# A change to a kernel

A Trainium2 kernel in raw Bass. Each change is traced through the code before it is run; then its result is given, and at the end why.

## The inputs

From the reference program:

~~~python
D_MODEL = 1024
BATCH = 1
SEQ = 256
DEPTH = 2
GRID_W = 64
CTX_LEN = 256
EPS = 1e-6
N_MOD = 6
MLA_HEADS = 4
Q_LORA = 256
KV_LORA = 128
QK_NOPE = 64
QK_ROPE = 32
V_HEAD = 64
MLA_WIDTH = MLA_HEADS * V_HEAD
MLA_SCALE = (QK_NOPE + QK_ROPE) ** -0.5
ROPE_THETA = 10000.0
Q_BLOCK = 128
SC_WIDTH = 256
SC_KERNEL = 3
SSD_HEADS = 8
SSD_HEAD_DIM = 64
SSD_WIDTH = SSD_HEADS * SSD_HEAD_DIM
SSD_GROUPS = 2
SSD_STATE = 64
SSD_CONV = 3
SSD_CHUNK = 128
SSD_GN = SSD_GROUPS * SSD_STATE
SSD_XBC = SSD_WIDTH + 2 * SSD_GN
D_MIX = MLA_WIDTH + SC_WIDTH + SSD_WIDTH
IN_MLA = Q_LORA + KV_LORA + QK_ROPE
IN_SC = 3 * SC_WIDTH
IN_SSD = SSD_WIDTH + SSD_XBC + 2 * SSD_HEADS
D_IN = IN_MLA + IN_SC + IN_SSD
D_FF = 4 * D_MODEL
HEAD_DIM = 64
PLE_DIM = 256
BLOCK = 128
N_MIXERS = 3
LN_EPS = 1e-5
DEEPNORM_ALPHA = (2 * DEPTH) ** 0.25
DEEPNORM_BETA = (8 * DEPTH) ** -0.25
A_GROUPS = ((128, 1), (512, 4), (2048, 16))
A_HEADS = D_MODEL // HEAD_DIM
A_WIDTH = A_HEADS * HEAD_DIM
def setup_inputs(seed=0):
    out = dict(first_inputs(seed))
    for name, value in second_inputs(seed + 1).items():
        if name != "x":
            out[name + "_2"] = value
    return out
def setup_inputs(seed=0):
    import zlib
    import numpy as np
    out = dict(_drawn_inputs(seed))
    spreads = {}
    factors = {'ctx': 4.209,
     'mla_q_norm': 8.0,
     'w_uq': 3.072,
     'mla_kv_norm': 8.0,
     'ssd_conv_b': 8.0,
     'ssd_d': 30.777,
     'b_sinks_2': 8.0,
     'ssd_a_log': 7.032,
     'ssd_dt_bias': 2.987,
     'ssd_norm': 3.229}
    for name, (base, spread) in spreads.items():
        noise = np.random.default_rng([zlib.crc32(name.encode()), seed]).standard_normal(out[name].shape)
        drawn = base * np.exp(spread * noise) if base else spread * noise
        out[name] = jnp.asarray(drawn.astype(out[name].dtype))
    for name, factor in factors.items():
        out[name] = (out[name] * factor).astype(out[name].dtype)
    return out
~~~

## The kernel

This version passes the check below. Parts that the changes do not touch are left out, as marked.

~~~python
import math
import numpy as np
import concourse.bass as bass
from concourse import mybir
F32 = mybir.dt.float32
F32R = mybir.dt.float32r
ALU = mybir.AluOpType
ACT = mybir.ActivationFunctionType
AX = mybir.AxisListType
P = 128
D = 1024
KC = D // P
SEQ = 256
T = 2 * SEQ
CTX = (0, SEQ)
X = (SEQ, T)
ALL = (0, T)
LAYERS = 2
EPS = 1e-6
LN_EPS = 1e-5
ALPHA = (2 * LAYERS) ** 0.25
MLA_HEADS, NOPE, ROPE, VH = 4, 64, 32, 64
QK = NOPE + ROPE
MLA_SCALE = QK ** -0.5
Q_LORA, KV_LORA = 256, 128
SSD_HEADS, STATE = 8, 64
CHUNKS = T // P
D_FF = 4 * D
COL_KV, COL_GB, COL_GC, COL_VAL, COL_Z, COL_XBC, COL_DT = 256, 416, 672, 928, 1184, 1696, 2464
D_IN = 2480
NEG = -1e30
HEAD = 64
HEADS = 16
# ... lines 34 to 39 stand in the diff
for _name, _n in (("b_mod", 48), ("g_pre_mix", 8), ("g_post_mix", 8), ("g_pre_ffn", 8), ("g_post_ffn", 8),
                  ("ssd_norm", 4), ("mla_q_norm", 2), ("mla_kv_norm", 1), ("sc_conv_w", 6), ("ssd_conv_w", 18),
                  ("ssd_conv_b", 6)):
    VEC[_name] = (_at, _n)
    _at += _n
VEC_ROWS = _at
# ... lines 46 to 52 stand in the diff
    freq = 1.0 / (np.float32(10000.0) ** (np.arange(0, HEAD, 2, dtype=np.float32) / np.float32(HEAD)))
    ang = (np.arange(SEQ, dtype=np.float32)[None, :] * freq.astype(np.float32)[:, None]).astype(np.float32)
    sign = np.where((i % HEAD) < HEAD // 2, -1.0, 1.0)[:, None]
    out["rope"] = np.stack([np.cos(ang)[i % 32], np.sin(ang)[i % 32] * sign], 1).astype(np.float32)
    half = ROPE // 2
    inv = np.float32(10000.0) ** (-np.arange(0, half, 2, dtype=np.float32) / np.float32(half))
    t = np.arange(SEQ)
    a_r = ((t // 64).astype(np.float32)[None, :] * inv[:, None]).astype(np.float32)
    a_c = ((t % 64).astype(np.float32)[None, :] * inv[:, None]).astype(np.float32)
    ang = np.concatenate([a_r, a_r, a_c, a_c], 0)
    sgn = np.where((np.arange(32) // 8) % 2 == 0, -1.0, 1.0)[:, None]
    axial = np.zeros((P, 2, SEQ), np.float32)
    axial[64:96, 0] = np.cos(ang)
    axial[64:96, 1] = np.sin(ang) * sgn
    out["axial"] = axial
    s, u = i[:, None], i[None, :]
    out["tri"] = np.stack([(s <= u), (s >= u)], 1).astype(np.float32)
    out["tri_neg"] = np.stack([np.where(s <= u, 0, NEG), np.where(s >= u, 0, NEG)], 1).astype(np.float32)
    last = np.zeros((P, 2, P), np.float32)
    last[P - 1, 0] = 1
    last[0, 1] = 1
    out["last"] = last
    sel = np.zeros((48, 16, P), np.float32)
    for h in range(16):
# ... lines 77 to 106 left out
class Waits:
    def __init__(self, engine):
        self.engine, self.reached = engine, {}
    def wait_ge(self, signal, value):
        if value > self.reached.get(signal.name, 0):
            self.reached[signal.name] = value
            self.engine.wait_ge(signal.sem, value)
class Unit:
    def __init__(self, kind, loads, n, key, id, blocks, x, t=None):
        self.kind, self.loads, self.n, self.key, self.id = kind, loads, n, key, id
        self.blocks, self.x, self.t = blocks, x, t
        self.first_half_done = False
def build(nc, A, out, counts):
    signals = {}
    def signal(name):
        signals[name] = Signal(name, nc.alloc_semaphore(name), None if counts is None else counts[name])
# ... lines 123 to 274 left out
    def region(start, items):
        made = []
        for name, shape, *dt in items:
            made.append(at(name, shape, start, *dt))
            start += size(shape)
        assert start <= end, (items[-1][0], start, end)
# ... lines 281 to 297 left out
    modT = [place(f"modT{i}", [P, 48, 2]) for i in range(LAYERS)]
# ... lines 299 to 303 left out
    dt_bias = place("dt_bias_sb", [P, LAYERS, 16])
    a_log = place("a_log_sb", [P, LAYERS, 16])
    d_skip = place("d_skip_sb", [P, LAYERS, 4])
    sinks = place("sinks_sb", [P, HEADS])
# ... lines 308 to 314 left out
    (vrow,), _ = region(R5, [("vrow", [P, 3, P])])
# ... lines 316 to 335 left out
    (XP0, XP1, TP), o = region(o, [("XP0", [P, 2, 258]), ("XP1", [P, 2, 258]), ("TP", [P, 2, 2, 258])])
    (Sin, ST, XTK), o = region(U0, [("Sin", [P, 4, 512]), ("ST", [P, 4, 512]), ("XTK", [P, 4, 640])])
    CST = at("CST", [P, T], R5 + 10 * size([P, T]), F32R)
    (FH, FL), _ = region(R5, [("FH", [P, KC, T], F32R), ("FL", [P, KC, T], F32R)])
    (R320, R321, FQ0, FQ1), _ = region(R5 + 2 * size([P, KC, T]), [(n, [P, T]) for n in ("R320", "R321", "FQ0", "FQ1")])
    XP, CV, PR, PT = [XP0, XP1], [CV0, CV1], [PR0, PR1], [PT0, PT1]
    MM_, Ce, ec, Bd = [M0, M1], [Ce0, Ce1], [ec0, ec1], [Bd0, Bd1]
    XN, H32, SQ, R32, FQ = [XN0, XN1, XN2, XN3], [H320, H321], [SQ0, SQ1], [R320, R321], [FQ0, FQ1]
    (HA, LA_, YH, YL), o = region(R3, [("HA", [P, KC, SEQ], F32R), ("LA2", [P, KC, SEQ], F32R), ("YH", [P, KC, SEQ], F32R), ("YL", [P, KC, SEQ], F32R)])
    (mask_a, mask_b, ptok), o = region(o, [("mask_a_sb", [P, 1152]), ("mask_b_sb", [P, 384]), ("ptok", [P, 2, LAYERS, 256])])
    (SH0, SH1, RR0, RR1, YA0, YA1, A0), o = region(o, [(n, [P, SEQ]) for n in ("SH0", "SH1", "RR0", "RR1")] + [("YA0", [P, 2, SEQ]), ("YA1", [P, 2, SEQ]), ("APT", [P, 1152])])
    APT = A0
    (PH, PL_), _ = region(o, [("PH", [P, 2, SEQ], F32R), ("PLo", [P, 2, SEQ], F32R)])
    (AP0, AP1), o = region(o, [("AP0", [P, 1152]), ("AP1", [P, 1152])])
    (AZ0, AZ1), o = region(o, [("AZ0", [P, 2, SEQ]), ("AZ1", [P, 2, SEQ])])
    S0 = o
    (AQ0, AQ1, AK0, AK1, AV0, AV1), o = region(o, [(n, [P, 3, 2, SEQ]) for n in ("AQ0", "AQ1", "AK0", "AK1", "AV0", "AV1")])
    (V32, PJ, SQ8, YO0, YO1), _ = region(S0, [("V32", [P, KC, SEQ]), ("PJ", [P, KC, SEQ]), ("SQ8", [P, KC, SEQ])] + [(f"YO{i}", [P, D]) for i in (0, 1)])
    YO = [YO0, YO1]
    SH, RR, YA, AP_, AZ, AQ, AK, AV = [SH0, SH1], [RR0, RR1], [YA0, YA1], [AP0, AP1], [AZ0, AZ1], [AQ0, AQ1], [AK0, AK1], [AV0, AV1]
    banks = [nc.alloc_psum_tensor(f"bank{i}", [P, 512], F32).ap() for i in range(4)]
    wide = nc.alloc_psum_tensor("bank45", [P, 1024], F32).ap()
    banks += [wide[:, 0:512], wide[:, 512:1024]]
    banks += [nc.alloc_psum_tensor(f"bank{i}", [P, 512], F32).ap() for i in (6, 7)]
# ... lines 360 to 366 stand in the diff
    small_w_in = nc.alloc_semaphore("small_w_in")
    masks_in = nc.alloc_semaphore("masks_in")
    stored = nc.alloc_semaphore("stored")
    units, steps = [], []
    def fm(w, rows, col, n, blocks, kind, key, x, t, between=None):
        src = w[rows:rows + D, col:col + n].rearrange("(k p) n -> p k n", p=P)
        u = Unit(kind, [(0, 8 * n, src)], n, key, len(units), blocks, x, t)
        units.append(u)
        unit_steps(u, between)
    def unit_steps(u, between):
        if between:
            u.first_half_done = True
            steps.append(("first_half", u))
            between()
        steps.append(("unit", u))
    def proj_unit(i, part, between=None):
        pw = A["ple_w_proj_2"][i]
        loads = [(512 * h, 512, pw[:, 512 * part + 256 * h:512 * part + 256 * h + 256].rearrange("(k p) n -> p k n", p=P)) for h in (0, 1)]
        u = Unit("proj", loads, 256, (i, part), len(units), None, ("p2", i))
        units.append(u)
        unit_steps(u, between)
    def mod_units(l, a, b):
        for i in range(a, b):
            fm(A["w_mod"][l], 0, 256 * i, 256, [(0, 256)], "mod", (l, i), None, None)
    two = [(0, P), (P, P)]
    def w_in_units(l):
        t1 = ALL if l == 0 else X
        w, x = A["w_in"][l], ("h", l, "mix")
        fm(w, 0, COL_KV, 160, [(0, P), (P, 32)], "win", (l, "kv"), x, [ALL] * 2)
        fm(w, 0, 0, 256, two, "win", (l, "q"), x, [t1] * 2)
        fm(w, 0, COL_XBC + 512, 272, two + [(256, 16)], "win", (l, "bc"), x, [ALL] * 3)
        fm(w, 0, COL_XBC, 256, two, "win", (l, "xs0"), x, [ALL] * 2)
        steps.append(("mla_norm", l))
        fm(w, 0, COL_XBC + 256, 256, two, "win", (l, "xs1"), x, [ALL] * 2)
        steps.append(("ssd_dt", l))
        fm(w, 0, COL_GC, 256, two, "win", (l, "gc"), x, [t1] * 2)
        fm(w, 0, COL_VAL, 256, two, "win", (l, "val"), x, [t1] * 2)
        steps.append(("ssd_cs", l))
        fm(w, 0, COL_GB, 256, two, "win", (l, "gb"), x, [t1] * 2)
        fm(w, 0, COL_Z, 256, two, "win", (l, "z0"), x, [t1] * 2)
        steps.append(("short_conv", l))
        fm(w, 0, COL_Z + 256, 256, two, "win", (l, "z1"), x, [t1] * 2)
# ... lines 409 to 422 left out
    for l in range(LAYERS):
# ... lines 424 to 452 left out
        for i in range(4):
            fm(A["w_out"][l], 0, 256 * i, 256, two, "wout", (l, i), ("y", l), [t1] * 2)
# ... lines 455 to 460 left out
        for g in range(4):
            for i in range(4):
                fm(A["w_ff1"][l], 0, g * D + 256 * i, 256, two, "ff1", (l, g, i), ("h", l, "ffn"), [t1] * 2)
                filler(1, (l + 1, 8))
            for i in range(4):
                fm(A["w_ff2"][l], g * D, 256 * i, 256, two, "ff2", (l, g, i), ("f", l, g), [t1] * 2)
# ... lines 467 to 472 left out
    aw = A["a_w_in_2"][0]
# ... lines 474 to 480 left out
    for i in range(LAYERS):
        x = ("x2", i)
        if i == 0:
            for hq in range(4):
                us = [(3 * g * D + off + 256 * hq, "a" + what, g) for g in range(3) for what, off in (("q", 0), ("k", D))]
                us += [(9 * D + 256 * hq, "az", 0)] + [(3 * g * D + 2 * D + 256 * hq, "av", g) for g in range(3)]
                for n, (col, kind, g) in enumerate(us):
                    fm(aw, 0, col, 256, two, kind, (i, hq, g), x, seq2)
# ... lines 489 to 492 left out
        else:
            src = A["b_w_in_2"][0]
            fm(src, 0, D, 256, [(0, P), (P, P)], "bkv", (i, 0), x, seq2)
            for hq in range(4):
                fm(src, 0, 256 * hq, 256, two, "aq", (i, hq, 0), x, seq2, att2_step if hq > 0 else None)
                if hq > 0:
                    att2_step()
                fm(src, 0, D + 256 + 256 * hq, 256, two, "az", (i, hq, 0), x, seq2, att2_step)
# ... lines 501 to 504 left out
        for j in range(4):
            fm(A["a_w_out_2" if i == 0 else "b_w_out_2"][0], 0, 256 * j, 256, two, "out2", (i, j), ("y2", i), seq2,
# ... lines 507 to 512 left out
        for j in range(4):
            fm(A["ple_w_gate_2"][i], 0, 256 * j, 256, two, "gate", (i, j), ("g2", i), seq2)
    steps.append(("out",))
    slot_due = [0] * RAW_SLOTS
    for u in units:
        slot_due[u.id % RAW_SLOTS] += 16 * len(u.loads)
        u.raw_due = slot_due[u.id % RAW_SLOTS]
# ... lines 520 to 522 left out
    last_win = {u.key[0]: u.id for u in units if u.kind == "win"}
    mla_last = {l: (l, MLA_HEADS - 1, 1) for l in range(LAYERS)}
# ... lines 525 to 528 left out
    def half_size(u):
        return 2 * u.n if u.kind == "proj" else 4 * u.n
    def segs(t):
        return [(s, slice(SEQ * s, SEQ * s + SEQ)) for s in (0, 1) if t[0] <= SEQ * s < t[1]]
    def vec(l, name, j=0, n=None):
        a, m = VEC[name]
# ... lines 535 to 540 left out
    def t_of(l):
        return ALL if l == 0 else X
    def x_parts(u):
        kind = u.x[0]
        if kind in ("h", "y"):
            return HH, HL
        if kind == "f":
            return FH, FL
        if kind == "p2":
            return PH, PL_
        return parts2(kind, u.x[1])
    def parts2(kind, i):
        return (HA, LA_) if (kind == "y2") == (i == 1) else (YH, YL)
    block = nc.Block()
    ctx_block = block.__enter__()
    @ctx_block.sync
    def _(engine):
        sp = Waits(engine)
        def load(dst, src, s):
            nc.sync.dma_start(dst, src).then_inc(s, 16)
        for j in range(2):
            load(xtok[:, j, :], A["ctx"][0, j * P:(j + 1) * P, :], x_in)
            load(xtok[:, 2 + j, :], A["x"][0, j * P:(j + 1) * P, :], x_in)
        def constant_tables():
# ... lines 565 to 570 stand in the diff
        for u in units:
            if u.id == RAW_SLOTS:
                constant_tables()
                small_weights(0)
            if u.id >= RAW_SLOTS:
                sp.wait_ge(s_lo_ready, s_lo_ready.at(2 * (u.id - RAW_SLOTS) + 1))
            for off, width, src in u.loads:
                dst = raw[u.id % RAW_SLOTS][:, off:off + width].rearrange("p (k n) -> p k n", n=u.n)
                load(dst, src, raw_in[u.id % RAW_SLOTS])
            if u.kind == "win" and u.key == (1, "kv"):
                sp.wait_ge(s_mla_v, s_mla_v.at((0, 3)))
                small_weights(1)
            if u.kind == "aq" and u.key == (0, 0, 0):
                sp.wait_ge(s_parts2, s_parts2.at((0, KC - 1)))
                load(mask_a, A["k_mask_a"], masks_in)
                load(mask_b, A["k_mask_b"], masks_in)
                for i in range(LAYERS):
                    load(ptok[:, :, i, :], A["p_2"][i, 0].rearrange("(a p) n -> p a n", p=P), masks_in)
        for j in range(2):
            sp.wait_ge(s_out_rows, s_out_rows.at((j, 1)))
            load(out[0, j * P:(j + 1) * P, :], YO[j], stored)
        engine.wait_ge(stored, 32)
    @ctx_block.tensor
    def _(engine):
        pe = Waits(engine)
        readers = [()] * 8
        def acquire(b, *read_by):
            for signal, key in readers[b]:
                pe.wait_ge(signal, signal.at(key))
            readers[b] = read_by
            return banks[b]
        gemm_turn = [0]
        def next_bank(tag, *read_by):
            gemm_turn[0] += 1
            bank_of[tag] = gemm_turn[0] % 3
            return acquire(gemm_turn[0] % 3, *read_by)
        def block_readers(u, bi):
            if u.kind == "win":
                return ((s_val if u.key[1] == "val" else s_u_out, u.key + (bi,)),)
            if u.kind in ("aq", "ak"):
# ... lines 611 to 613 left out
            signal = {"wout": s_y_copy, "ff1": s_relu, "ff2": s_f_add, "av": s_v2, "az": s_z2, "gate": s_sg, "out2": s_v32}[u.kind]
# ... lines 615 to 628 left out
        def unit(u, halves=(0, 1)):
            if u.kind == "mod":
                b = next_bank((u.id, 0), (s_mod_row, u.key))
                pe.wait_ge(s_cs, s_cs.at(0))
                for half in (0, 1):
                    s = (2 * u.id + half) % HALF_SLOTS
                    pe.wait_ge(s_lo_ready, s_lo_ready.at(2 * u.id + half))
# ... lines 636 to 640 left out
                    ins.then_inc(*s_gemm.tick(("half", 2 * u.id + half), ("blk", u.id, half)))
# ... lines 642 to 644 left out
            if u.kind == "proj":
                xh, xl = x_parts(u)
                for half in halves:
                    s = (2 * u.id + half) % HALF_SLOTS
                    pe.wait_ge(s_lo_ready, s_lo_ready.at(2 * u.id + half))
                    for j in range(2):
                        m = 4 * u.key[1] + 2 * half + j
                        b = next_bank((u.id, 2 * half + j), (s_pj, (u.key[0], m)))
# ... lines 653 to 656 left out
                        keys = [("blk", u.id, 2 * half + j)] + ([("half", 2 * u.id + half)] if j == 1 else [])
# ... lines 658 to 661 left out
            for half in halves:
                s = (2 * u.id + half) % HALF_SLOTS
                pe.wait_ge(s_lo_ready, s_lo_ready.at(2 * u.id + half))
                for bi, (c0, m) in enumerate(u.blocks):
                    t = u.t[bi]
                    token_major = u.kind == "av" or (u.kind == "bkv" and bi == 1)
                    if half == 0:
                        if token_major and u.kind == "bkv":
                            open_[bi] = tuple(next_bank((u.id, 1 + tt), *block_readers(u, 1 + tt)) for tt in (0, 1))
                        else:
                            open_[bi] = next_bank((u.id, bi), *block_readers(u, bi))
                    b = open_[bi]
                    for kk in range(4):
# ... lines 675 to 677 left out
                        if u.kind == "av":
# ... lines 679 to 697 left out
                    if bi == len(u.blocks) - 1:
                        keys.append(("half", 2 * u.id + half))
                    if half == 1:
                        keys.append(("blk", u.id, bi))
                    if keys:
                        ins.then_inc(*s_gemm.tick(*keys))
        def init():
            engine.wait_ge(vec_in, 16 * (1 + len(VEC2)))
            rows(2)
        def rows(i):
            n = VEC_ROWS if i < 2 else VEC2_ROWS
            b = next_bank(("vec", i), (s_vt, i))
            nc.tensor.transpose(b[:, 0:n], vrow[0:n, i, :], ident[0:n, 0:n]).then_inc(*s_init_t.tick(("vec", i)))
        def init_x():
            engine.wait_ge(rows_in, 16 * LAYERS * len(VEC))
            rows(0)
            rows(1)
            engine.wait_ge(x_in, 64)
# ... lines 716 to 720 left out
        def total(summed, key, src, n, ready, ready_key, read_by):
            b = acquire(7, read_by)
            pe.wait_ge(ready, ready.at(ready_key))
            nc.tensor.matmul(b[:, 0:n], ones, src, start=True, stop=True).then_inc(*summed.tick(key))
# ... lines 725 to 734 left out
        def mla_proj(l):
            t = t_of(l)
            n = t[1] - t[0]
            engine.wait_ge(small_w_in, 32 * (l + 1))
# ... lines 739 to 873 left out
        def att2(ih):
# ... lines 875 to 882 left out
            for g in range(G):
                pe.wait_ge(s_rope2, s_rope2.at((i, h // 4, g, "aq", blk)))
# ... lines 885 to 893 left out
        def att2_turn(ih, batches):
# ... lines 895 to 903 left out
            for n in batches:
                b = acquire(6 if n % 2 == 0 else 7, (s_pt2, (ih, n)))
                for o, src in dst:
                    if o // 512 == n:
                        ins = nc.tensor.transpose(b[:, o % 512:o % 512 + P], p_[:, src:src + P], ident)
# ... lines 909 to 937 left out
        def p_split(i):
            engine.wait_ge(masks_in, 64)
# ... lines 940 to 942 left out
                    ins = nc.tensor.transpose(b[:, k * SEQ + j * P:k * SEQ + (j + 1) * P], ptok[:, j, i, k * P:(k + 1) * P], ident)
            ins.then_inc(*s_p_t.tick(i))
        def out_step():
            for j in range(2):
                for k in range(KC):
                    if k % 4 == 0:
                        b = acquire(3 + k // 4, (s_out_rows, (j, k // 4)))
                    pe.wait_ge(s_x2_new, s_x2_new.at((1, k)))
                    ins = nc.tensor.transpose(b[:, (k % 4) * P:(k % 4) * P + P], XT[:, k, SEQ + j * P:SEQ + (j + 1) * P], ident)
                    if k % 4 == 3:
                        ins.then_inc(*s_out_t.tick((j, k // 4)))
        for st in steps:
            kind, args = st[0], st[1:]
            if kind == "unit":
                unit(args[0], (1,) if args[0].first_half_done else (0, 1))
            elif kind == "first_half":
                unit(args[0], (0,))
            elif kind == "init":
                init()
            elif kind == "init_x":
                init_x()
            elif kind == "mod_flush":
                mod_flush()
            elif kind == "norm_sum":
# ... lines 967 to 973 stand in the diff
                mla_norm(*args)
            elif kind == "mla_proj":
                mla_proj(*args)
            elif kind == "mla_att":
                mla_att(*args)
            elif kind == "ssd_dt":
                ssd_dt(*args)
            elif kind == "ssd_cs":
                ssd_cs(*args)
            elif kind == "ssd_tok":
                ssd_tok(*args)
            elif kind == "ssd_g":
                ssd_g(*args)
            elif kind == "ssd_state":
                ssd_state(*args)
            elif kind == "ssd_head":
                ssd_head(*args)
            elif kind == "ssd_out":
                ssd_out(*args)
            elif kind == "att2":
                newest, next_, oldest = args
                if oldest:
                    att2_pv(oldest)
                if next_:
                    att2_turn(next_, (0,))
                if newest:
                    att2(newest)
                if next_ and next_[0] == 0:
                    att2_turn(next_, (1, 2))
            elif kind == "p_split":
                p_split(*args)
            elif kind == "ln_sum":
                ln_sum(*args)
            elif kind == "ln":
                ln(*args)
            elif kind == "out":
                out_step()
    @ctx_block.scalar
    def _(engine):
        act = Waits(engine)
        nc.scalar.dma_start(ident, A["k_ident"]).then_inc(vec_in, 16)
        for name, (r, m) in VEC2.items():
            src = {"c": A["c"][0], "c_ctx": A["c_ctx"]}.get(name)
# ... lines 1017 to 1022 stand in the diff
        def splits(upto):
            while split_at[0] <= min(upto, N_HALF - 1):
                h = split_at[0]
                u = units[h // 2]
                if h % 2 == 0:
                    engine.wait_ge(raw_in[u.id % RAW_SLOTS], u.raw_due)
                if h >= HALF_SLOTS:
                    act.wait_ge(s_gemm, s_gemm.at(("half", h - HALF_SLOTS)))
                n = half_size(u)
                f(whi[h % HALF_SLOTS][:, 0:n], raw[u.id % RAW_SLOTS][:, (h % 2) * n:(h % 2) * n + n], ACT.Copy)\
                    .then_inc(*s_hi_ready.tick(h))
                split_at[0] += 1
        late = []
        def run_late():
            while late:
                late.pop(0)()
                act.wait_ge(*so_far())
        def bank(u, bi):
            act.wait_ge(s_gemm, s_gemm.at(("blk", u.id, bi)))
            return banks[bank_of[(u.id, bi)]]
        def square_y(l, which, m):
            t = t_of(l)
            if which == "mix":
                act.wait_ge(s_y_copy, s_y_copy.at((l, m // 2, m % 2)))
            else:
                act.wait_ge(s_f_add, s_f_add.at((l, 3, m // 2, m % 2)))
            if m >= 2:
                act.wait_ge(s_acc, s_acc.at(("p", l, which, m - 2)))
            f(SQ[m % 2][:, t[0]:t[1]], YM[:, m, t[0]:t[1]], ACT.Square, scale=2 * D ** -0.5).then_inc(*s_sq.tick(("p", l, which, m)))
# ... lines 1052 to 1058 stand in the diff
            kind = u.kind
            if kind == "mod":
                n = mod_no[u.key]
                if n >= 2:
                    act.wait_ge(s_mod_col, s_mod_col.at(mods[n - 2]))
                act.wait_ge(s_gemm, s_gemm.at(("blk", u.id, 1)))
                f(mrow[n % 2][0:4, :], banks[bank_of[(u.id, 0)]][0:4, 0:256], ACT.Copy).then_inc(*s_mod_row.tick(u.key))
            elif kind == "win":
                l, part = u.key
                if part == "val":
                    return
                for bi, (c0, m) in enumerate(u.blocks):
                    b = bank(u, bi)
                    t = u.t[bi]
                    ps = b[0:m, 0:t[1] - t[0]]
                    key = s_u_out.tick
                    if part == "kv" and bi == 0:
                        f(CK, ps, ACT.Copy).then_inc(*key(u.key + (bi,)))
                    elif part == "kv":
                        f(KR[64:96, :], ps, ACT.Copy).then_inc(*key(u.key + (bi,)))
                    elif part in ("q", "gc", "gb"):
                        dst = {"q": QC, "gc": GC, "gb": GB}[part]
                        f(dst[:, bi, t[0]:t[1]], ps, ACT.Copy).then_inc(*key(u.key + (bi,)))
                    elif part in ("z0", "z1"):
# ... lines 1083 to 1122 left out
            elif kind in ("aq", "ak") or kind == "bkv":
# ... lines 1124 to 1133 left out
                if kind == "bkv":
                    for tt in (0, 1):
                        b = bank(u, 1)
                        b = banks[bank_of[(u.id, 1 + tt)]]
                        src = b[:, 0:P].rearrange("p (h d) -> p h d", h=2)
                        for dup in (0, 1):
                            ins = f(AV[0][:, 0:2, tt, 64 * dup:64 * dup + 64], src, ACT.Copy)
                        ins.then_inc(*s_vb2.tick(tt))
            elif kind == "av":
# ... lines 1143 to 1153 left out
            elif kind == "proj":
                i, part = u.key
                for n in range(4):
                    if n == 2:
                        splits(2 * u.id + 3)
# ... lines 1159 to 1192 left out
        def half_root(summed, key, src, dst, eps):
            act.wait_ge(summed, summed.at(key))
            f(dst, src, ACT.Abs_reciprocal_sqrt, bias=eps_c[:, eps:eps + 1]).then_inc(*s_rs.tick(key))
# ... lines 1196 to 1265 left out
        def ssd_dt(l):
            act.wait_ge(s_ab, s_ab.at(l))
            f(EX, AB, ACT.Exp, scale=-1.0).then_inc(*s_ex.tick(l))
            f(AA[:, 0, :], a_log[:, l, :], ACT.Exp).then_inc(*s_aa.tick(l))
# ... lines 1270 to 1326 left out
        def att2(ih):
# ... lines 1328 to 1331 left out
            for j, (a, n) in enumerate(((0, G * P), (G * P, G * SEQ))):
# ... lines 1333 to 1335 left out
                if i == 1:
                    f(small[:, c + 8 + j:c + 9 + j], sinks[:, h:h + 1], ACT.Exp, bias=small[:, c + 2 + j:c + 3 + j])\
# ... lines 1338 to 1344 left out
            for n in range((G * 384 + 511) // 512):
                w = min(512, G * 384 - 512 * n)
                act.wait_ge(s_t2, s_t2.at((ih, n)))
                f(APT[:, 512 * n:512 * n + w], banks[6 if n % 2 == 0 else 7][:, 0:w], ACT.Copy).then_inc(*s_pt2.tick((ih, n)))
        def att2_y(ih):
            i, h = ih
            if h % 4 == 3:
                act.wait_ge(s_ya, s_ya.at(ih))
                for b in (0, 1):
                    k = 2 * (h // 4) + b
                    f(parts2("y2", i)[0][:, k, :], YA[(h // 4) % 2][:, b, :], ACT.Copy).then_inc(*s_y2_hi.tick((i, k)))
        act.wait_ge(s_ones, s_ones.at(1))
        for st in steps:
            kind, args = st[0], st[1:]
            act.wait_ge(*so_far())
            if kind == "unit":
                unit(args[0])
            elif kind == "init":
                init()
            elif kind == "init_x":
                init_x()
            elif kind == "silu_c":
                silu_c()
            elif kind == "norm_sum":
# ... lines 1369 to 1375 stand in the diff
            elif kind == "post":
                post(*args)
            elif kind == "mla_norm":
                mla_norm(*args)
            elif kind == "mla_proj":
                mla_proj(*args)
            elif kind == "mla_att":
                mla_att(*args)
            elif kind == "ssd_dt":
                ssd_dt(*args)
            elif kind == "ssd_cs":
                ssd_cs(*args)
            elif kind == "ssd_tok":
                ssd_tok(*args)
            elif kind == "ssd_g":
                ssd_g(*args)
            elif kind == "ssd_state":
                ssd_state(*args)
            elif kind == "ssd_head":
                ssd_head(*args)
            elif kind == "ssd_out":
                ssd_out(*args)
            elif kind == "y_split":
                y_split(*args)
# ... lines 1400 to 1435 left out
    def _(engine):
        dve = Waits(engine)
# ... lines 1438 to 1440 left out
        def splits(upto):
            while split_at[0] <= min(upto, N_HALF - 1):
                h = split_at[0]
                u = units[h // 2]
                dve.wait_ge(s_hi_ready, s_hi_ready.at(h))
                n = half_size(u)
                v.tensor_tensor(wlo[h % HALF_SLOTS][:, 0:n], raw[u.id % RAW_SLOTS][:, (h % 2) * n:(h % 2) * n + n],
                                whi[h % HALF_SLOTS][:, 0:n].bitcast(F32), ALU.subtract).then_inc(*s_lo_ready.tick(h))
                split_at[0] += 1
        late = []
        def run_late():
            while late:
                late.pop(0)()
                dve.wait_ge(*so_far())
        def chain(ins):
            ins.then_inc(*s_dve_chain.tick(s_dve_chain.n))
            dve.wait_ge(*so_far())
        def bank(u, bi):
            dve.wait_ge(s_gemm, s_gemm.at(("blk", u.id, bi)))
            return banks[bank_of[(u.id, bi)]]
        def rest(dst, src, hi, ready):
            v.tensor_tensor(dst, src, hi.bitcast(F32), ALU.subtract).then_inc(*ready)
        def add_square(key, k, sl):
            dve.wait_ge(s_sq, s_sq.at(key + (k,)))
            if k == 0:
                ins = v.tensor_copy(ACC[:, sl], SQ[0][:, sl])
            else:
                dve.wait_ge(s_acc, s_acc.at(key + (k - 1,)))
                ins = v.tensor_tensor(ACC[:, sl], ACC[:, sl], SQ[k % 2][:, sl], ALU.add)
            ins.then_inc(*s_acc.tick(key + (k,)))
# ... lines 1471 to 1477 stand in the diff
            kind = u.kind
            if kind == "mod":
                n = mod_no[u.key]
                if n > 0:
                    mod_flush(mods[n - 1])
            elif kind == "win":
                l, part = u.key
                if part == "val":
                    for bi in (0, 1):
                        t = u.t[bi]
                        b = bank(u, bi)
                        dve.wait_ge(s_u_out, s_u_out.at((l, "gc", bi)))
                        dve.wait_ge(s_pads, s_pads.at(l))
                        s0, ns = (0, 2) if l == 0 else (1, 1)
                        v.tensor_tensor(TP[:, bi, s0:2, 1:257], b[:, 0:t[1] - t[0]].rearrange("p (s t) -> p s t", s=ns),
                                        GC[:, bi, t[0]:t[1]].rearrange("p (s t) -> p s t", s=ns), ALU.mult)\
                            .then_inc(*s_val.tick((l, "val", bi)))
                elif part in ("bc", "xs0", "xs1"):
                    for bi in (0, 1):
                        j = 4 + bi if part == "bc" else 2 * int(part[2]) + bi
                        n = xp_turn[0]
                        dve.wait_ge(s_u_out, s_u_out.at(u.key + (bi,)))
                        if n >= 2:
                            dve.wait_ge(s_xc, s_xc.at(("n", n - 2)))
                        conv(l, "ssd_conv_w", j, 6, XP[n % 2], CV[n % 2].rearrange("p (s t) -> p s t", s=2), s_conv, n)
# ... lines 1503 to 1539 left out
            elif kind in ("aq", "ak", "bkv"):
                for bi in ((0, 1) if kind != "bkv" else (0,)):
# ... lines 1542 to 1550 left out
                    if kind != "bkv":
                        if hq >= 2:
                            dve.wait_ge(s_s2, s_s2.at((i, 4 * (hq - 2) + 3)))
                        dst = (AQ if kind == "aq" else AK)[hq % 2]
# ... lines 1555 to 1595 left out
        def conv(l, name, j, blocks, src, dst, signal, key, s0=0):
            dve.wait_ge(s_vt, s_vt.at(l))
            w = [vec(l, name, blocks * k + j) for k in range(3)]
            chain(v.tensor_scalar(dst, src[:, s0:2, 0:256], w[0], None, ALU.mult))
            chain(v.scalar_tensor_tensor(out=dst, in0=src[:, s0:2, 1:257], scalar=w[1], in1=dst, op0=ALU.mult, op1=ALU.add))
            ins = v.scalar_tensor_tensor(out=dst, in0=src[:, s0:2, 2:258], scalar=w[2], in1=dst, op0=ALU.mult, op1=ALU.add)
# ... lines 1602 to 1627 left out
        def refine(key, src, h, tmp, eps):
            dve.wait_ge(s_rs, s_rs.at(key))
            chain(v.scalar_tensor_tensor(out=tmp, in0=h, scalar=-1.0, in1=h, op0=ALU.mult, op1=ALU.mult))
            chain(v.scalar_tensor_tensor(out=tmp, in0=src, scalar=4 * eps, in1=tmp, op0=ALU.add, op1=ALU.mult))
# ... lines 1632 to 1730 left out
        def short_conv(l):
            t = t_of(l)
            s0 = 0 if l == 0 else 1
            for j in (0, 1):
                dve.wait_ge(s_val, s_val.at((l, "val", j)))
                y = YM[:, 2 + j, t[0]:t[1]]
                conv(l, "sc_conv_w", j, 2, TP[:, j], y.rearrange("p (s t) -> p s t", t=SEQ), None, None, s0)
                dve.wait_ge(s_u_out, s_u_out.at((l, "gb", j)))
                v.tensor_tensor(y, y, GB[:, j, t[0]:t[1]], ALU.mult).then_inc(*s_sc.tick((l, j)))
        def ssd_dt(l):
            dve.wait_ge(s_ssd_a, s_ssd_a.at((l, "dt")))
            ps = banks[3][:, 0:64].rearrange("p (c h) -> p c h", c=4)
            v.tensor_tensor(XR, ps, bc(dt_bias[:, l:l + 1, :], [P, 4, 16]), ALU.add).then_inc(*s_xr.tick(l))
# ... lines 1744 to 1812 left out
        def ssd_head(l, h):
# ... lines 1814 to 1838 left out
            if h > 0:
# ... lines 1840 to 1842 left out
                v.scalar_tensor_tensor(out=YM[r, 4 + g // 2, t0:T], in0=XC[r, g // 2, t0:T], scalar=d_skip[r, l, g // 2:g // 2 + 1],
# ... lines 1844 to 1865 left out
        def att2(ih):
# ... lines 1867 to 1871 left out
            if ih == (0, 0):
                engine.wait_ge(masks_in, 64)
# ... lines 1874 to 1906 left out
            if h % 4 == 3:
                buf = (h // 4) % 2
                hi, lo = parts2("y2", i)
                for b in (0, 1):
                    k = 2 * (h // 4) + b
                    dve.wait_ge(s_y2_hi, s_y2_hi.at((i, k)))
                    rest(lo[:, k, :], YA[buf][:, b, :], hi[:, k, :], s_parts_y2.tick((i, k)))
        dve.wait_ge(s_ones, s_ones.at(1))
        for at_step, st in enumerate(steps):
            kind, args = st[0], st[1:]
            dve.wait_ge(*so_far())
            if kind == "unit":
                unit(args[0])
            elif kind == "silu_c":
                dve.wait_ge(s_cs_hi, s_cs_hi.at(0))
                v.tensor_tensor(cs[:, :, 2:4], cs32.rearrange("p c k -> p k c"), cs[:, :, 0:2].bitcast(F32), ALU.subtract)\
                    .then_inc(*s_cs.tick(0))
            elif kind == "mod_flush":
                for key in mods:
                    if at_step > mod_step[key] and key not in flushed:
                        mod_flush(key)
            elif kind == "mod_fuse":
                mod_fuse(*args)
            elif kind == "norm_sum":
# ... lines 1931 to 1937 stand in the diff
            elif kind == "post":
                post(*args)
            elif kind == "mla_norm":
                run_late()
                mla_norm(*args)
            elif kind == "mla_proj":
                mla_proj(*args)
            elif kind == "mla_att":
                mla_att(*args)
            elif kind == "short_conv":
                short_conv(*args)
            elif kind == "ssd_dt":
                ssd_dt(*args)
            elif kind == "ssd_cs":
                ssd_cs(*args)
            elif kind == "ssd_state":
                ssd_state(*args)
            elif kind == "ssd_rec":
                ssd_rec(*args)
            elif kind == "ssd_head":
                ssd_head(*args)
            elif kind == "ssd_out":
                ssd_out(*args)
            elif kind == "y_split":
# ... lines 1962 to 1978 left out
                    .then_inc(*s_p_lo.tick(i))
            elif kind == "ln_sum":
                i = args[0]
                run_late()
                dve.wait_ge(s_ln_stat, s_ln_stat.at((i, "mean")))
                for k in range(KC):
                    v.tensor_tensor(V32[:, k, :], V32[:, k, :], SH[0], ALU.subtract).then_inc(*s_ln_d.tick((i, k)))
            elif kind == "ln":
                i = args[0]
                refine(("ln", i), banks[7][:, 0:SEQ], SH[1], RR[1], LN_EPS)
                dve.wait_ge(s_inv, s_inv.at(("ln", i)))
                hi, lo = parts2("g2", i)
                for k in range(KC + 1):
                    if k < KC:
                        v.scalar_tensor_tensor(out=V32[:, k, :], in0=V32[:, k, :], scalar=vec2(f"ln_g{i}", k), in1=SH[1],
                                               op0=ALU.mult, op1=ALU.mult).then_inc(*s_ln_v.tick((i, k)))
                    if k > 0:
                        dve.wait_ge(s_ln_v, s_ln_v.at((i, k - 1)))
                        dve.wait_ge(s_g2_hi, s_g2_hi.at((i, k - 1)))
                        v.scalar_tensor_tensor(out=lo[:, k - 1, :], in0=V32[:, k - 1, :], scalar=vec2(f"ln_b{i}", k - 1),
                                               in1=hi[:, k - 1, :].bitcast(F32), op0=ALU.add, op1=ALU.subtract)\
                            .then_inc(*s_parts_g2.tick((i, k - 1)))
    @ctx_block.gpsimd
# ... lines 2002 to 2023 stand in the diff
        nc.gpsimd.memset(small, 0.0).then_inc(*s_ones.tick(1))
        for st in steps:
            kind, args = st[0], st[1:]
            pool.wait_ge(*so_far())
            if kind == "norm":
                l, which = args
                t = ALL if which == "mix" else t_of(l)
                sl = slice(t[0], t[1])
                pool.wait_ge(s_inv, s_inv.at(("n", l, which)))
                for k in range(1, KC, 2):
                    pool.wait_ge(*so_far())
                    if k >= 4:
                        pool.wait_ge(s_hh, s_hh.at((l, which, k - 4)))
                        pool.wait_ge(s_h32, s_h32.at((l, which, k - 4)))
                    nc.gpsimd.tensor_tensor(XN[k % 4][:, sl], XT[:, k, sl], RS[:, sl], ALU.mult)\
                        .then_inc(*s_xn_pool.tick((l, "n", which, k)))
                if which == "mix":
                    if l > 0:
                        pool.wait_ge(s_x_new, s_x_new.at((l - 1, "ffn", KC - 1)))
                    nc.gpsimd.memset(CST[0:48].bitcast(F32), 0.0)
                    nc.gpsimd.memset(XP0, 0.0)
                    nc.gpsimd.memset(XP1, 0.0)
                    nc.gpsimd.memset(TP, 0.0).then_inc(*s_pads.tick(l))
# ... lines 2047 to 2068 left out
    return {name: s.mine for name, s in signals.items()}
_INS = ['x', 'c', 'ctx', 'c_ctx', 'w_mod', 'b_mod', 'g_pre_mix', 'w_in', 'mla_q_norm', 'w_uq', 'mla_kv_norm', 'w_ukv',
        'sc_conv_w', 'ssd_conv_w', 'ssd_conv_b', 'ssd_a_log', 'ssd_dt_bias', 'ssd_d', 'ssd_norm', 'w_out',
        'g_post_mix', 'g_pre_ffn', 'w_ff1', 'w_ff2', 'g_post_ffn', 'p_2', 'a_w_in_2', 'a_w_out_2', 'b_w_in_2',
        'b_sinks_2', 'b_w_out_2', 'ln_g_2', 'ln_b_2', 'ple_w_proj_2', 'ple_w_gate_2']
def kernel(**inputs):
# ... lines 2075 to 2079 left out
    def program(counts):
        nc = _bacc.Bacc("TRN2", target_bir_lowering=False, num_devices=1)
        arrays, A = {}, {}
        for name in _INS:
            a = _np.ascontiguousarray(inputs[name])
            arrays[f"in_{name}_dram"] = a
            A[name] = nc.dram_tensor(f"in_{name}_dram", a.shape, _mybir.dt.from_np(a.dtype), kind="ExternalInput").ap()
        for name, a in tables.items():
            arrays[f"k_{name}_dram"] = a
            A["k_" + name] = nc.dram_tensor(f"k_{name}_dram", a.shape, _mybir.dt.from_np(a.dtype), kind="ExternalInput").ap()
        out = nc.dram_tensor("out_0_dram", (1, SEQ, D), F32, kind="ExternalOutput").ap()
        return nc, arrays, build(nc, A, out, counts)
# ... lines 2092 to 2095 left out
~~~

## The check

Each version is built for the chip and then run in the instruction-level simulator with its race detector on. The run must end, and the outputs must be finite and agree with the reference within bounds. A version can fail by a data race, a semaphore race, a deadlock, NaN or inf, wrong values, a read of memory that it has not written, or a refusal by the build. The simulator fills memory that was never written with NaN and refuses most reads of bytes that still belong to an earlier tile.

## Change 1, to the kernel above

~~~diff
--- before.py
+++ after.py
@@ -34,6 +34,7 @@
 SCALE = HEAD ** -0.5
 RAW_SLOTS, HALF_SLOTS = 3, 4
 UNIT_COLS = 272
+AHEAD = 4
 HALF = 4 * UNIT_COLS
 VEC = {}
 _at = 0
@@ -46,7 +47,7 @@
 VEC2 = {"c": (0, 8), "c_ctx": (8, 8), "ln_g0": (16, 8), "ln_g1": (24, 8), "ln_b0": (32, 8), "ln_b1": (40, 8)}
 VEC2_ROWS = 48
 LOG1P_TERMS = 9
-CONSTS, SHARED = 6, 4 * LAYERS + 1
+CONSTS = 6 + 4 * LAYERS + 1
 def constants():
     i = np.arange(P)
     out = {"ident": np.eye(P, dtype=np.float32)}
@@ -360,7 +361,6 @@
     bank_of = {}
     raw_in = [nc.alloc_semaphore(f"raw_in{i}") for i in range(RAW_SLOTS)]
     consts_in = nc.alloc_semaphore("consts_in")
-    shared_in = nc.alloc_semaphore("shared_in")
     x_in = nc.alloc_semaphore("x_in")
     vec_in = nc.alloc_semaphore("vec_in")
     rows_in = nc.alloc_semaphore("rows_in")
@@ -565,6 +565,14 @@
             for name, dst in (("rope", rope), ("axial", axial), ("tri", tri), ("tri_neg", tri_neg), ("last", last)):
                 load(dst, A["k_" + name], consts_in)
             load(sel[0:48], A["k_sel"], consts_in)
+            for l in range(LAYERS):
+                nc.sync.dma_start(dt_bias[:, l, :], A["ssd_dt_bias"][l].rearrange("a b -> (a b)").partition_broadcast(P)).then_inc(consts_in, 16)
+                nc.sync.dma_start(a_log[:, l, :], A["ssd_a_log"][l].rearrange("a b -> (a b)").partition_broadcast(P)).then_inc(consts_in, 16)
+                for odd in (0, 1):
+                    with nc.allow_non_contiguous_dma(reason="eight values per layer"):
+                        nc.sync.dma_start(d_skip[64 * odd:64 * odd + 64, l, :],
+                                            A["ssd_d"][l].rearrange("(j two) -> two j", two=2)[odd].partition_broadcast(64)).then_inc(consts_in, 16)
+            nc.sync.dma_start(sinks, A["b_sinks_2"][0].partition_broadcast(P)).then_inc(consts_in, 16)
         def small_weights(l):
             load(w_uq, A["w_uq"][l].rearrange("(k p) n -> p k n", p=P), small_w_in)
             load(w_ukv, A["w_ukv"][l], small_w_in)
@@ -967,7 +975,6 @@
                 norm_sum(*args)
             elif kind == "consts":
                 engine.wait_ge(consts_in, 16 * CONSTS)
-                engine.wait_ge(shared_in, 16 * SHARED)
             elif kind == "post":
                 post(*args)
             elif kind == "mla_norm":
@@ -1017,6 +1024,14 @@
             if src is None:
                 src = A[name[:4] + "_2"][int(name[-1])]
             nc.scalar.dma_start(vrow[r:r + m, 2, :], src.rearrange("(a p) -> a p", p=P)).then_inc(vec_in, 16)
+        for l in range(LAYERS):
+            for name, (r, m) in VEC.items():
+                src = A[name][l]
+                if name in ("sc_conv_w", "ssd_conv_w"):
+                    src = src.rearrange("a (b p) -> (a b) p", p=P)
+                else:
+                    src = src.rearrange("(a p) -> a p", p=P)
+                nc.scalar.dma_start(vrow[r:r + m, l, :], src).then_inc(rows_in, 16)
         f = nc.scalar.activation
         Signal.newest[0] = None
         split_at = [0]
@@ -1052,7 +1067,7 @@
         xp_turn = [0]
         sh_turn = [0]
         def unit(u):
-            splits(2 * u.id + (2 if u.kind == "proj" else 3))
+            splits(2 * u.id + (3 if u.kind == "proj" else AHEAD))
             act.wait_ge(*so_far())
             run_late()
             act.wait_ge(*so_far())
@@ -1369,7 +1384,6 @@
                 norm_sum(*args)
             elif kind == "consts":
                 engine.wait_ge(consts_in, 16 * CONSTS)
-                engine.wait_ge(shared_in, 16 * SHARED)
                 f(sel_r[0:48], sel[0:48], ACT.Copy).then_inc(*s_sel.tick(0))
             elif kind == "norm":
                 norm(*args)
@@ -1471,7 +1485,7 @@
         xp_turn = [0]
         sh_turn = [0]
         def unit(u):
-            splits(2 * u.id + 3)
+            splits(2 * u.id + (3 if u.kind == "proj" else AHEAD))
             dve.wait_ge(*so_far())
             run_late()
             dve.wait_ge(*so_far())
@@ -1931,7 +1945,6 @@
                 norm_sum(*args)
             elif kind == "consts":
                 engine.wait_ge(consts_in, 16 * CONSTS)
-                engine.wait_ge(shared_in, 16 * SHARED)
                 v.tensor_scalar(sinks8, sinks, 1.0 / SCALE, None, ALU.mult).then_inc(*s_sinks8.tick(0))
             elif kind == "norm":
                 norm(*args)
@@ -2002,22 +2015,6 @@
     def _(engine):
         pool = Waits(engine)
         Signal.newest[0] = None
-        for l in range(LAYERS):
-            for name, (r, m) in VEC.items():
-                src = A[name][l]
-                if name in ("sc_conv_w", "ssd_conv_w"):
-                    src = src.rearrange("a (b p) -> (a b) p", p=P)
-                else:
-                    src = src.rearrange("(a p) -> a p", p=P)
-                nc.gpsimd.dma_start(vrow[r:r + m, l, :], src).then_inc(rows_in, 16)
-        for l in range(LAYERS):
-            nc.gpsimd.dma_start(dt_bias[:, l, :], A["ssd_dt_bias"][l].rearrange("a b -> (a b)").partition_broadcast(P)).then_inc(shared_in, 16)
-            nc.gpsimd.dma_start(a_log[:, l, :], A["ssd_a_log"][l].rearrange("a b -> (a b)").partition_broadcast(P)).then_inc(shared_in, 16)
-            for odd in (0, 1):
-                with nc.allow_non_contiguous_dma(reason="eight values per layer"):
-                    nc.gpsimd.dma_start(d_skip[64 * odd:64 * odd + 64, l, :],
-                                        A["ssd_d"][l].rearrange("(j two) -> two j", two=2)[odd].partition_broadcast(64)).then_inc(shared_in, 16)
-        nc.gpsimd.dma_start(sinks, A["b_sinks_2"][0].partition_broadcast(P)).then_inc(shared_in, 16)
         nc.gpsimd.memset(ones, 1.0).then_inc(*s_ones.tick(0))
         nc.gpsimd.memset(eps_c[:, 0:1], 4 * EPS)
         nc.gpsimd.memset(eps_c[:, 1:2], 4 * LN_EPS)
~~~

### Trace

1. The hunks in diff order.
   - `AHEAD = 4` is new.
   - `CONSTS` becomes 6 + 8 + 1 = 15 and `SHARED` goes.
   - The semaphore `shared_in` goes.
   - `constant_tables()` on sync gains loads into `dt_bias`, `a_log`, `d_skip` and `sinks`, on `consts_in`.
   - The PE `consts` step loses a wait.
   - The scalar queue gains the `vrow` loads on `rows_in`.
   - ACT `unit` splits to 2u+3 (proj) or 2u+4 (others). It was 2u+2 and 2u+3.
   - ACT `consts` loses a wait.
   - DVE `unit` splits to 2u+3 (proj) or 2u+4. It was 2u+3.
   - DVE `consts` loses a wait.
   - The gpsimd block loses all those DMAs.

2. Does the count of `consts_in` still match? `constant_tables` loads rope, axial, tri, tri_neg, last and sel, which is 6. Per layer it adds dt_bias, a_log and two d_skip halves, 4 each, so 8; sinks adds 1. The total is 15, and the waits ask 16 * 15 = 240, the whole sum. The Trainium skill on DMA says only the full increment shows that data landed; since the wait is for the total of all the DMAs sharing the semaphore, no partial count can satisfy it.

3. Do the users of the moved tensors sit behind a wait? DVE reads `sinks` just after its `consts_in` wait, and reads `dt_bias` and `d_skip` in `ssd_dt` and `ssd_head`. ACT reads `a_log` and `sinks`. Both engines take `consts_in` in the step that previously took `shared_in`, so every user previously ordered by that wait remains ordered at the same place. No printed use of `shared_in` survives.

4. Does the sync queue reach those loads? `constant_tables()` runs at `u.id == 3`, before the `s_lo_ready` wait of that unit, behind three raw loads that wait on nothing. The added DMAs wait on nothing either. They are plain copies with no cast, with a broadcast or stepped source, and `d_skip` keeps its `allow_non_contiguous_dma`. Sync DMA is HWDGE, which takes plain copies; descriptors are few.

5. `rows_in`: ACT issues LAYERS * len(VEC) DMAs, 2 * 11, each adding 16. PE waits `16 * LAYERS * len(VEC)` in `init_x`, unchanged. The destinations are rows of `vrow[:, 0..1, :]`, disjoint from index 2 that `vec_in` covers. The issue comes before any ACT wait, so it cannot be held back. The ACT `Signal.newest[0] = None` still follows. On gpsimd, the memsets of `ones` and `eps_c` come first now, and neither depended on those DMAs.

6. Slots under `AHEAD`. For non-proj u, ACT splits through h = 2u+4. At u = 0 it does h = 0..4: h = 4 belongs to unit 2 (raw slot 2, loaded without a wait), whi slot 0, and waits `s_gemm` of half 0. At u = 10, h = 24 goes to whi slot 0 and waits on half 20, the last user of slot 0. At the end `min(upto, N_HALF - 1)` stops it. DVE writes `wlo` after `s_hi_ready.at(h)`, which ACT increments only after that gemm wait. So the overwrite is ordered for both parts.

7. Raw reuse: h = 2u+4 reads unit u+2, whose load waits `s_lo_ready` of 2(u+2-3)+1 = 2u-1. DVE made 2u-1 at a previous unit, at the latest at u-1 (up to 2u+1 if proj, 2u+2 otherwise). The load can go, so ACT is not stuck on `raw_in`.

8. The new wait is on half 2u, the first half of the very unit, taken before ACT reads that unit's blocks. Can PE finish half 2u without ACT or DVE doing unit u? It needs `lo_ready` 2u, made earlier by step 7's count; banks; and x parts for kk 0..3. The printed tick `("half", 2u)` is on the last block of half 0, so it does not need half 1. At u = 0, a mod unit would need `s_cs`; ACT's old unit already had to wait on `("blk", u.id, 1)` of it, so `silu_c` must precede it in the steps.

9. Banks for half 0: with two blocks per unit over three banks, block 1 of u takes the bank of block 0 of u-1. Example: u-1 on turns 4, 5 (banks 1, 2), u on turns 6, 7 (banks 0, 1). The reader of bank 1 must have run. For `val` the reader is the DVE multiply inside `unit`; for kv, q, gc and gb it is the ACT copy inside `unit`; for mod it is the ACT `mrow` copy; all precede unit u in their queues. `bc` fills three banks, and xs0 waits on `s_u_out`. The readers of wout, ff2, aq and out2 are in left-out lines.

10. Deferred work: `splits` runs before `run_late()` on both engines. Does half 0 of u need something left in `late` by u-1? Take ff1 to ff2: the last ff1 unit makes k = 6, 7, which belong to half 1 of ff2 (4 to 7); k = 0..3 come from i = 0, 1, and any late work of those has run by i = 2, 3. So half 0 closes. Steps such as `mla_norm` and `ln_sum` on DVE call `run_late()` themselves. Which functions append to `late` is left out, so this stays a small residue.

11. `first_half` units: PE runs half 0 of u, then the att2 steps, then half 1. ACT and DVE skip `first_half`, do att2, then `unit(u)`, where half 2u is already issued ahead of att2 on PE. Its weights 2u and 2u+1 were split by the end of the splits at u-1. No circle appears.

12. Proj: four blocks over three banks means half 1 block 1 waits for `s_pj` of block 0, so anything past 2u+3 there would be more delicate. It stays at 2u+3, which waits on half 2u-1 of the unit before; that half cannot need unit u's evacuation. The inner `splits(2 * u.id + 3)` becomes empty. The next non-proj unit v catches up with 2v+2..2v+4, waiting on halves 2v-2, 2v-1 and 2v. DVE's limit for proj is what it was.

13. Weighing: the counts match, slot reuse is ordered by `s_gemm`, and the moved DMAs keep their waits. The riskiest new access is the write to `whi[h % 4]` for h = 2u+4, closed by `act.wait_ge(s_gemm, s_gemm.at(("half", h - HALF_SLOTS)))`. The one place for failure is a deadlock through a deferred bank reader in lines left out; nothing printed shows one. The forecast is a pass.

Verdict before the run: it passes the check (chance of passing: 80 in 100).

### Result

The version deadlocked.

~~~text
DeadlockException: Deadlock detected!
simulate(): machine quiescent with 12 timeline(s) still parked — deadlock:
  Core 0: DVE waits for ACT, ACT waits for SP, SP waits for DVE.
  Core 0: DVE is stuck at I-18479 (TensorTensor, kernel.py:1461): hi_ready (Sem135) is 282 and must be >= 283. ACT I-14085 (Activation, kernel.py:1047) would add 1, but comes 1 instruction after I-14084, where ACT is stuck; 135 more instructions would add to it.
  Core 0: ACT is stuck at I-14084 (EventSemaphore, just before kernel.py:1047): raw_in0 (Sem236) is 752 and must be >= 768. SP I-514 (DMACopy, kernel.py:560) would add 16, but comes 4 instructions after I-509, where SP is stuck; 23 more instructions would add to it.
  Core 0: SP is stuck at I-509 (DMACopy, kernel.py:560): parts2 (Sem181) is 0 and must be >= 8. DVE I-18536 (TensorTensor, kernel.py:1476) would add 1, but comes 33 instructions after I-18479, where DVE is stuck; 15 more instructions would add to it.
  Core 0: PE is stuck at I-7495 (Matmult, kernel.py:732): acc (Sem102) is 28 and must be >= 32. DVE I-18482 (TensorTensor, kernel.py:1483) would add 1, but comes 2 instructions after I-18479, where DVE is stuck; 3 more instructions would add to it.
  Core 
~~~

## Trying a fix

The message names a ring that step 7 of the trace missed. ACT needs `raw_in0` at 768, the 48th load of slot 0, so unit 141; DVE needs `hi_ready` at 283, which is half 282, the first half of that unit. SP would load it only after the `s_parts2.at((0, KC - 1))` wait, which stands behind the load of `aq` with key (0, 0, 0), unit 140. `AHEAD = 4` makes unit 139 ask for half 2 * 139 + 4 = 282; the old bound was 281, in unit 140. `parts2` is made by DVE 33 instructions after its stop, in a step that follows unit 139. One repair is to put unit 141's load before that wait. Unit 141 is the `ak` unit with key (0, 0, 0), so the mask block moves behind it and `AHEAD` stays. The similar `s_mla_v` wait at (1, "kv") was already passed and concerns layer 0.

~~~diff
--- before.py
+++ after.py
@@ -589,5 +589,5 @@
                 sp.wait_ge(s_mla_v, s_mla_v.at((0, 3)))
                 small_weights(1)
-            if u.kind == "aq" and u.key == (0, 0, 0):
+            if u.kind == "ak" and u.key == (0, 0, 0):
                 sp.wait_ge(s_parts2, s_parts2.at((0, KC - 1)))
                 load(mask_a, A["k_mask_a"], masks_in)
~~~

Unit 141's load then waits only for half 277, long made, so unit 139 can finish and DVE reaches `parts2`. Unit 140 asks for half 284, in unit 142, behind the moved wait, but `parts2` precedes unit 140 on DVE, as the old half 283 required. The masks keep their overlay guard and the count of 64. The residue is a bank reader deferred through `late` in the attention or proj units, which this run never reached. Chance of passing: 76 in 100.

The patched version passed the check.

The pass confirms that moving the mask block behind the `ak` load opens the ring, and that nothing hidden behind it fails in the simulator; the patched version was not run on a chip. It is a cure: `AHEAD` and the `parts2` guard stay. The mask loads give up one place in the SP order. Behind `aq` (0, 0, 1) would also put unit 141's load ahead of the wait, but that version was not run.

## Why change 1 failed

The rule comes from the code: `load` and `sp.wait_ge` share the SP stream, so a wait there holds every later raw load.

Before the change, `unit` split no further than 2u + 3, inside unit u + 1. At u = 139 that is unit 140, whose load stood ahead of the wait.

A chip would hang too (not run): the Trainium skill on debugging hangs names unsatisfiable semaphore waits, and its DMA page puts waits on the issuing sequencer.

The trace in hindsight. Step 7 went wrong: "The load can go, so ACT is not stuck on `raw_in`." It tested the load of unit u+2 only against `s_lo_ready`, and assumed that was the one wait ahead of it on SP. The sync block also holds the waits on `s_parts2` and `s_mla_v`. No step visited either.

Putting u+2 just past the `aq` unit with key (0, 0, 0) would have raised the question whether DVE makes `parts2` before or after unit u. The lines that make it are left out; the message shows that it comes after unit 139's splits, which closes the ring. The PE order of `next_bank` was examined at length, but SP order only at start-up in step 4.

Step 13's "nothing printed shows one" spoke of a deadlock through a deferred bank reader. The patched version passed, so that risk did not come true; the deadlock lay in the loading queue, which the weighing left out. The remaining counts (15 constants, 22 rows, slots of four) hold on recount.

To carry over. When a step comes to need a load earlier than before, as when the split distance in `unit` grows into a further unit, walk the loading queue for every wait ahead of that load. Ask whether the increment it waits for depends, directly or through another engine, on the step that now needs the load.
